# A change to a kernel

A Trainium2 kernel in raw Bass. Each change is traced through the code before it is run; then its result is given, and at the end why.

## The inputs

From the reference program:

~~~python
D_MODEL = 1024
BATCH = 1
SEQ = 2048
DEPTH = 1
DEC_BATCH = 1
DEC_SEQ = 32
PAST_LEN = 2048
CHUNK = 64
CONV_DIM = D_MODEL // 2
CONV_W = 3
N_HEADS = 8
HEAD_DIM = 64
ATT_DIM = N_HEADS * HEAD_DIM
QBLOCK = 128
FORGET_BIAS = 2.0
LN_EPS = 1e-5
ALPHA = (2.0 * DEPTH) ** 0.25
BETA = (8.0 * DEPTH) ** -0.25
IN_COLS = 4 * CONV_DIM + 3 * ATT_DIM + N_HEADS + ATT_DIM + 2 * D_MODEL
kernel_name = "hybrid_shortconv_fox_stream_step"
_drawn_inputs = setup_inputs
def setup_inputs(seed: int = 0) -> dict:
    key = jax.random.key(seed)
    ks = jax.random.split(key, 18)
    n = jax.random.normal
    f32 = jnp.float32
    return {
        "x_prompt": n(ks[0], (BATCH, SEQ, D_MODEL), f32),
        "x_sample": n(ks[1], (DEC_BATCH, DEC_SEQ, D_MODEL), f32),
        "cache_k": n(ks[2], (DEPTH, DEC_BATCH, PAST_LEN, N_HEADS, HEAD_DIM), f32),
        "cache_v": n(ks[3], (DEPTH, DEC_BATCH, PAST_LEN, N_HEADS, HEAD_DIM), f32),
        "cache_logf": jax.nn.log_sigmoid(FORGET_BIAS + n(ks[4], (DEPTH, DEC_BATCH, PAST_LEN, N_HEADS), f32)),
        "state_conv": n(ks[5], (DEPTH, DEC_BATCH, CONV_W - 1, CONV_DIM), f32),
        "ln_in_g": 1.0 + 0.02 * n(ks[6], (D_MODEL,), f32),
        "ln_in_b": 0.02 * n(ks[7], (D_MODEL,), f32),
        "w_in": n(ks[8], (DEPTH, D_MODEL, IN_COLS), f32) * D_MODEL ** -0.5,
        "b_f": FORGET_BIAS + 0.1 * n(ks[9], (DEPTH, N_HEADS), f32),
        "conv_w": n(ks[10], (DEPTH, CONV_W, CONV_DIM), f32) * CONV_W ** -0.5,
        "w_proj_a": n(ks[11], (DEPTH, CONV_DIM, D_MODEL), f32) * (CONV_DIM ** -0.5 * BETA),
        "w_proj_b": n(ks[12], (DEPTH, ATT_DIM, D_MODEL), f32) * (ATT_DIM ** -0.5 * BETA),
        "w_out": n(ks[13], (DEPTH, D_MODEL, D_MODEL), f32) * (D_MODEL ** -0.5 * BETA),
        "ln_g": 1.0 + 0.02 * n(ks[14], (DEPTH, D_MODEL), f32),
        "ln_b": 0.02 * n(ks[15], (DEPTH, D_MODEL), f32),
    }
def setup_inputs(seed=0):
    import zlib
    import numpy as np
    out = dict(_drawn_inputs(seed))
    spreads = {}
    factors = {'cache_k': 6.839,
     'cache_v': 5.028,
     'cache_logf': 8.0,
     'state_conv': 4.178,
     'ln_g': 2.875,
     'ln_b': 2.865}
    for name, (base, spread) in spreads.items():
        noise = np.random.default_rng([zlib.crc32(name.encode()), seed]).standard_normal(out[name].shape)
        drawn = base * np.exp(spread * noise) if base else spread * noise
        out[name] = __import__('jax').numpy.asarray(drawn.astype(out[name].dtype))
    for name, factor in factors.items():
        out[name] = (out[name] * factor).astype(out[name].dtype)
    return out
~~~

## The kernel

This version passes the check below. Parts that the changes do not touch are left out, as marked.

~~~python
from contextlib import ExitStack
import concourse.bass as bass
from concourse import mybir
F32 = mybir.dt.float32
F32R = mybir.dt.float32r
BF16 = mybir.dt.bfloat16
ALU = mybir.AluOpType
ACT = mybir.ActivationFunctionType
AX_X = mybir.AxisListType.X
P = 128
D = 1024
KT = D // P
SEQ = 2048
DEC = 32
# ... lines 15 to 20 left out
H = 8
# ... lines 22 to 26 left out
QW = 512
# ... lines 28 to 33 left out
GT = 696
CK = GT // 2
NG = 3
HK = KT // 2
KINDS = [x for j in range(4) for x in (("A1", j), ("KV", j), ("A2", j), ("QZ", j), ("G", 2 * j), ("G", 2 * j + 1))]
PER = len(KINDS)
NSETS = NG * PER
NPRO = 7
MIXED = (1, 3, 4, 6)
LAST_PROMPT = SEQ - 2 * GT
# ... lines 44 to 52 stand in the diff
          y_prompt, y_sample, k_prompt, v_prompt, logf_prompt, conv_prompt,
          k_sample, v_sample, logf_sample, conv_sample):
# ... lines 55 to 92 left out
    def __call__(self, name, shape, at, dt=F32):
# ... lines 94 to 129 left out
    at = LEAD_PER * (i - LEAD_AT)
# ... lines 131 to 133 left out
    at, u = {}, 0
# ... lines 135 to 139 left out
        for what, before in (("k", 2), ("v", 1)):
# ... lines 141 to 157 left out
def front(nc, held, s, g_out, lead, x_prompt, x_sample, ln_in, w_tiles, w_f, b_f, conv_w, cache_logf, state_conv, ident, causal,
          k_prompt, v_prompt, logf_prompt, conv_prompt, k_sample, v_sample, logf_sample, conv_sample):
    with ExitStack() as ctx:
# ... lines 161 to 163 left out
        wf = sb("wf", [P, KT, P], 5120, F32R)
        raw = [sb("raw0", [P, 2, KT, P], 6144), sb("raw1", [P, 2, KT, P], 46032)]
        xh = sb("xh", [P, NPRO, HK, CK], 8192, F32R)
# ... lines 167 to 170 left out
        ht = sb("ht", [P, KT, GT], 20480)
        xl = sb("xl", [P, NPRO, HK, CK], 26048, F32R)
# ... lines 173 to 178 left out
        wf32 = sb("wf32", [P, KT, H], 49392)
        past_rows = sb("past_rows", [P, NB, H], 49472)
        res = sb("res", [P, 2, 2, GT], 49872)
# ... lines 182 to 196 left out
        power, bias, last_c = small[:, 34:35], small[0:H, 35:36], small[0:H, 36:37]
        edge = small[:, 40:48].rearrange("p (j x) -> p j x", j=CONV // P)
        cw = small[:, 48:60].rearrange("p (j x) -> p j x", j=CONV // P)
        bank_a, bank_b, bank_c, bank_d = pb("a"), pb("b"), pb("c"), pb("d")
        tb = [pb(f"t{i}") for i in range(2)]
        fb = [pb(f"f{i}") for i in range(2)]
        wh, wl = wq[:, 0], wq[:, 1]
# ... lines 204 to 207 left out
        fz, fe, flf, fcum = (scr[0:H, i * GT:(i + 1) * GT] for i in range(4))
        const_in, factors_in, wf_in, past_in = sem("const_in"), sem("factors_in"), sem("wf_in"), sem("past_in")
        factors_turned, factors_done = sem("factors_turned"), sem("factors_done")
        zeroed, wf_hi, wf_lo, wf_sum = sem("zeroed"), sem("wf_hi"), sem("wf_lo"), sem("wf_sum")
        x_in = [sem(f"x_in{i}") for i in range(NBLK)]
        h_out = [sem(f"h_out{i}") for i in range(NBLK)]
        stats_done, aggr_done, var_done, rstd_done, h_done = (
            sem(x) for x in ("stats", "aggr", "var", "rstd", "h_done"))
        turned, t_read = sem("turned"), sem("t_read")
        x_sum, x_hi, x_lo = sem("x_sum"), sem("x_hi"), sem("x_lo")
        raw_in = [sem(f"raw_in{i}") for i in range(2)]
        w_sum, prod = sem("w_sum"), sem("prod")
        w_hi = [sem(f"w_hi{k}") for k in range(NPRO)]
        w_lo = [sem(f"w_lo{k}") for k in range(NPRO)]
        w_kept = {k: sem(f"w_kept{k}") for k in MIXED}
        w_back = {k: sem(f"w_back{k}") for k in MIXED}
        p1_done, c11_done, u2_done, u3_done, c22_done, c21_done, c12_done = (
            sem(x) for x in ("p1_done", "c11", "u2_done", "u3_done", "c22", "c21", "c12"))
# ... lines 226 to 231 left out
        f_done, zl_done, z_done, soft, logf_done, summed, fhi_done, flo_done, lr_out, ck_out = (
            sem(x) for x in ("f_done", "zl", "z_done", "soft", "logf", "summed", "fhi", "flo", "lr_out",
                             "ck_out"))
# ... lines 235 to 238 left out
        uses = turn_uses()
        first_banks = ((tb[0], tb[1], bank_b, bank_c, bank_d, fb[1], bank_a, fb[0]),
                       (tb[0], tb[1], bank_b, bank_c, bank_d, fb[1], fb[0], tb[1]))
        def rows_read(n):
            return uses["norm", n, 1] + 1 if n >= NBLK else uses["first", n // 3, KT - 1] + 1
        ck_all = ck_out, 32 * NG + 80
        BH = slice(CK, GT)
        AH = slice(0, CK)
# ... lines 247 to 263 stand in the diff
            r = raw[i % 2]
            return (r[:, 0, 0:HK], s2[:, :, :], r[:, 0, HK:KT], r[:, 0, 0:HK], r[:, 1, 0:HK], r[:, 1, HK:KT],
# ... lines 266 to 272 stand in the diff
            return 32 * u if u <= 16 else 32 * 16 + 48 * (u - 16)
        def oh_before(n):
# ... lines 275 to 287 left out
        def _(sp):
            def load_x(n):
                at = GT * (n // NBLK) + P * (n % NBLK)
                rows, q = norm_rows(n), x_in[n % NBLK]
                if n >= NBLK:
                    before = n - NBLK if n < NBLK + 3 else n - 3
# ... lines 294 to 348 left out
            def v_split_out(i, n):
# ... lines 350 to 353 left out
                for to, of in (("vh", oh), ("vl", ol)):
                    src = of[:, n % 2, :].bitcast(F32).rearrange("p (a c) -> p a c", a=NBLK)
                    sp.dma_start(s[to][at:at + full, ch].rearrange("(a p) c -> p a c", p=P), src[:, 0:NBLK - 1, :])\
                      .then_inc(oh_out[n % 2], 16)
# ... lines 358 to 364 stand in the diff
                sp.wait_ge(ck_out, 32 * NG)
                sp.wait_ge(lead_ones, 2)
# ... lines 367 to 410 left out
            for i in range(NSETS + 2):
# ... lines 412 to 431 left out
                if kind_of(i - 2) == "A1" and g == NG - 1:
                    sp.wait_ge(u_done, (i - 2) // 6 + 1)
                    ch = channels(i - 2)
                    end = LAST_PROMPT + 2
                    sp.dma_start(conv_prompt[ch, :], U[:, end - 2:end]).then_inc(frames_out, 16)
                    end = LAST_PROMPT + 4 + DEC
# ... lines 438 to 505 left out
            for b in range(NBLK):
                sp.wait_ge(h_out[b], 16 * NG)
# ... lines 508 to 515 left out
        def _(pe):
            def product(i, idx):
# ... lines 518 to 534 stand in the diff
                to = (bank_a, bank_b, bank_a, bank_b, bank_c, bank_d, bank_c)[idx][:, 0:CK]
                for k in range(HK):
                    first = idx in (0, 1, 4, 5) and k == 0
                    skip = not idx in (0, 1, 4, 5)
                    end = k == HK - 1
# ... lines 540 to 545 stand in the diff
                    pe.wait_ge(t_read, u - 1)
                return tb[u % 2]
            def turn_norm(n):
                rows = norm_rows(n)
                pe.wait_ge(h_done, n + 1)
                for half in range(2):
                    to = turn_bank(uses["norm", n, half])
# ... lines 553 to 563 left out
            def turn_rows(what, i, x):
                for half in range(2):
                    to = turn_bank(uses[what, i, half])
                    for b in range(4 * half, min(4 * half + 4, NBLK)):
                        w = min(P, GT - b * P)
                        last = pe.transpose(to[0:w, (b % 4) * P:(b % 4 + 1) * P], res[:, i % 2, x, b * P:b * P + w],
# ... lines 570 to 582 stand in the diff
                            end = n == len(parts) - 1 and k == HK - 1
                            pe.matmul(fb[c][:, 0:CK], wf[:, at + k, :], xh[:, slot, k, :], start=first, stop=False)
                            last = pe.matmul(fb[c][:, 0:CK], wf[:, at + k, :], xl[:, slot, k, :], start=False, stop=end)
                    last.then_inc(f_done, 1)
            def lead_unit(u):
                i, c = UNITS[u]
                w = unit_width(u)
                bank = fb[u % 2]
# ... lines 591 to 603 left out
            pe.transpose(fb[0][:, 0:2 * KT], factor_rows[:, :], eye[0:2 * KT, 0:2 * KT]).then_inc(factors_turned, 1)
            pe.wait_ge(factors_done, 1)
            for n in FIRST[0]:
                pe.wait_ge(h_done, n + 1)
                for c in range(KT):
                    turn_first(0, n, c)
            for n in FIRST[1]:
                pe.wait_ge(h_done, n + 1)
# ... lines 612 to 643 stand in the diff
                if i == NSETS - 1:
                    pe.wait_ge(split, 1)
                    pe.transpose(fb[0][0:2 * NB, 0:P], neg_max[:, :].bitcast(F32), eye[:, :]).then_inc(lead_turned, 1)
                if live:
# ... lines 648 to 654 stand in the diff
                n = norm_at(i, 2)
                if n is not None:
                    turn_norm(n)
                if i % PER == 4 and live:
                    g = i // PER
                    pe.wait_ge(logf_done, g + 1)
                    to = turn_bank(uses["logf", g])
# ... lines 662 to 674 left out
                if live:
                    product(i, 5)
                if live and i % PER == 0:
                    forget(i // PER)
# ... lines 679 to 686 stand in the diff
                    act.wait_ge(raw_in[i % 2], 32 * (i // 2) + 32)
# ... lines 688 to 707 stand in the diff
                    for k in range(HK):
                        c = half * HK + k
                        last = act.activation(ht[:, c, at:at + rows], tb[u % 2][:, k * P:k * P + rows], ACT.Identity,
                                              bias=factors[:, 1, c:c + 1], scale=factors[:, 0, c:c + 1])
                    last.then_inc(t_read, 1)
            def evict_first(batch, c):
                at, w = batch * 3 * P, (3 * P, GT - 3 * P)[batch]
                act.wait_ge(turned, uses["first", batch, c] + 1)
                act.activation(ht[:, c, at:at + w], first_banks[batch][c][:, 0:w], ACT.Identity,
                               bias=factors[:, 1, c:c + 1], scale=factors[:, 0, c:c + 1]).then_inc(t_read, 1)
# ... lines 718 to 736 left out
            def res_free(i):
# ... lines 738 to 744 left out
                if was == "KV":
                    act.wait_ge(ol_done, 4 * r + 1)
                    act.wait_ge(turned, uses["k", i - 2, 1] + 1)
                if was == "A1":
                    act.wait_ge(u_done, r + 1)
                if was == "A2":
# ... lines 751 to 758 stand in the diff
            act.wait_ge(factors_done, 1)
            for c in range(HK):
                evict_first(0, c)
            high_x(0, 0)
            for c in range(HK, KT):
                evict_first(0, c)
# ... lines 765 to 791 stand in the diff
                    high_x(g + 1, 0)
                    high_x(g + 1, 1)
                if kind_of(i - 2) == "A2":
                    act.wait_ge(y2_done, (i - 2) // 6 + 1)
                    high_out(4 * ((i - 2) // 6) + 2, res[:, i % 2, 1, :])
                if live and made(i, 6):
                    high_w(i, 6)
                if live and i % PER == 0:
                    high_x(g, 6)
                if i == 0:
                    act.wait_ge(wf_sum, 1)
                    act.activation(wf[:, HK:KT, 64:64 + H], wf32[:, 0:HK, :], ACT.Copy).then_inc(wf_hi, 1)
                if prev == "KV":
                    n = (i - 1) // 6
                    evict_rows("v", i - 1, 2 * n)
                    act.wait_ge(t_read, uses["v", i - 1, 1] + 1)
                    act.wait_ge(oh_out[1], oh_before(4 * n + 1))
# ... lines 809 to 816 stand in the diff
                if more:
                    high_w(i + 1, 2)
                if kind_of(i - 2) == "KV":
                    evict_rows("k", i - 2, 2 * ((i - 2) // 6) + 1)
                if i == NSETS - 1:
                    act.wait_ge(lead_turned, 1)
                    act.activation(neg_rows[:, :], fb[0][0:2 * NB, 0:P], ACT.Copy).then_inc(rows_done, 1)
                if i == NSETS:
                    act.wait_ge(c22_done, i)
                    act.wait_ge(c21_done, i)
                    act.wait_ge(c11_done, i)
                    act.activation(res[:, b, 1], res[:, b, 1], ACT.Sigmoid).then_inc(act_done, 1)
# ... lines 829 to 834 left out
                if prev == "A2":
                    act.activation(res[:, b, 0, :], res[:, b, 0, :], ACT.Silu).then_inc(act_done, 1)
                if prev == "QZ":
                    act.activation(res[:, b, 1, :], res[:, b, 1, :], ACT.Silu).then_inc(act_done, 1)
                if prev == "G" and i < NSETS:
                    act.activation(res[:, b], res[:, b], ACT.Sigmoid).then_inc(act_done, 1)
                if i == NSETS:
                    act.activation(res[:, b, 0, BH], res[:, b, 0, BH], ACT.Sigmoid).then_inc(act_done, 1)
                if more and made(i + 1, 1):
                    high_w(i + 1, 1)
                if last_of_group(i):
                    high_x(g + 1, 2)
                if more and made(i + 1, 3):
                    high_w(i + 1, 3)
# ... lines 849 to 859 stand in the diff
                if live and i % PER == 4:
                    n = GT if g < NG - 1 else LAST_PROMPT
                    act.wait_ge(summed, g + 1)
                    act.activation(fz[:, 0:n].bitcast(F32R), fcum[:, 0:n], ACT.Copy, scale=-8.0).then_inc(fhi_done, 1)
                    u = uses["logf", g]
# ... lines 865 to 870 left out
                    act.activation(lr[0:w, NBLK - 1, :], tb[u % 2][0:w, full:full + H], ACT.Copy).then_inc(t_read, 1)
                if i in (2 * PER + 6, 2 * PER + 7):
                    if i == 2 * PER + 6:
                        act.wait_ge(h_done, NG * NBLK)
                    for half in range(2):
                        q = 2 * (i - 2 * PER - 6) + half
                        u = uses["past", q]
                        act.wait_ge(turned, u + 1)
                        act.activation(past_c[:, q * 512:(q + 1) * 512], tb[u % 2][0:H, :], ACT.Copy).then_inc(t_read, 1)
                if i == 2 * PER + 10:
                    for half in range(2):
                        act.wait_ge(past_sum, 2 * half + 2)
# ... lines 883 to 889 stand in the diff
                    tail = slice(LAST_PROMPT, LAST_VALID)
                    act.activation(fz[:, tail].bitcast(F32R), fcum[:, tail], ACT.Copy, scale=-8.0).then_inc(fhi_done, 1)
                if more and made(i + 1, 4):
                    high_w(i + 1, 4)
                if last_of_group(i):
                    high_x(g + 1, 4)
# ... lines 896 to 909 left out
        def _(dve):
# ... lines 911 to 925 left out
            def sums_w(i):
                dve.wait_ge(raw_in[i % 2], 32 * (i // 2) + 32)
                dve.wait_ge(*lo_ready(i, 0))
                dve.tensor_tensor(operand(i, 3), operand(i, 0), operand(i, 4), ALU.subtract).then_inc(w_sum, 1)
                dve.tensor_tensor(operand(i, 4), operand(i, 4), operand(i, 5), ALU.add).then_inc(w_sum, 1)
                if i:
                    dve.wait_ge(*lo_ready(i - 1, 1))
                dve.wait_ge(w_sum, 4 * i + 1)
                dve.tensor_tensor(operand(i, 1), operand(i, 5), operand(i, 3), ALU.subtract).then_inc(w_sum, 1)
            def sum_w4(i):
                dve.wait_ge(*lo_ready(i, 2))
                dve.wait_ge(w_sum, 4 * i + 3)
                dve.tensor_tensor(operand(i, 6), operand(i, 2), operand(i, 1), ALU.subtract).then_inc(w_sum, 1)
            def low_w(i, idx):
# ... lines 940 to 947 stand in the diff
                dve.wait_ge(oh_out[n % 2], oh_before(n))
                dve.tensor_tensor(ol[:, n % 2, 0:w], src, oh[:, n % 2, 0:w].bitcast(F32), ALU.subtract).then_inc(ol_done, 1)
# ... lines 950 to 1021 left out
            dve.memset(wf[:, 0:HK, :].bitcast(F32), 0.0).then_inc(zeroed, 1)
            dve.memset(wf[:, HK:KT, :].bitcast(F32), 0.0).then_inc(zeroed, 1)
# ... lines 1024 to 1028 left out
            def last_sum(g):
                dve.wait_ge(*x_ready(g, 2))
                dve.wait_ge(x_sum, 4 * g + 3)
# ... lines 1032 to 1078 stand in the diff
                    low_out(4 * r2, res[:, b, 0, :])
                    low_out(4 * r2 + 1, rb[:, :, :].rearrange("p a c -> p (a c)"))
                if kind2 == "A2":
                    gated(i - 2)
# ... lines 1083 to 1093 stand in the diff
                read_units(lead_units(i, 0, 2))
                if live and made(i, 6):
# ... lines 1096 to 1105 stand in the diff
                    sums_w(i + 1)
                if last_of_group(i):
                    low_x(g + 1, 0)
# ... lines 1109 to 1116 stand in the diff
                    low_out(4 * r2 + 2, res[:, b, 1, :])
                if kind2 == "A1":
                    taps(i - 2)
                if n is not None:
                    stat(n)
                if last_of_group(i):
# ... lines 1123 to 1133 stand in the diff
                    whole_max()
                if i == 2 * PER + 12:
# ... lines 1136 to 1138 left out
                if more:
                    low_w(i + 1, 2)
# ... lines 1141 to 1156 left out
                if g < NG - 1 and i % PER == 20:
                    for b in range(3, NBLK):
                        dve.wait_ge(h_out[b], 16 * (g + 2))
                    dve.wait_ge(t_read, rows_read(NBLK * (g + 2) - 1))
                    dve.tensor_tensor(tmp[0], upper[:, :, BH], lower[:, :, BH], ALU.subtract).then_inc(x_sum, 1)
                if g < NG - 1 and i % PER == 21:
                    dve.tensor_tensor(lower[:, :, BH], lower[:, :, BH], lower[:, :, AH], ALU.subtract).then_inc(x_sum, 1)
                if g < NG - 1 and i % PER == 22:
                    dve.wait_ge(x_sum, 4 * (g + 1) + 2)
                    dve.tensor_tensor(tmp[1], upper[:, :, BH], lower[:, :, BH], ALU.subtract).then_inc(x_sum, 1)
                if live and i % PER == 1:
# ... lines 1168 to 1174 stand in the diff
                    dve.scalar_tensor_tensor(out=flf, in0=fz, scalar=0.0, in1=fe, op0=ALU.min, op1=ALU.subtract)\
                       .then_inc(logf_done, 1)
# ... lines 1177 to 1180 left out
                    dve.tensor_tensor_scan(fcum[:, 0:n], ones[:, 0:1].broadcast_to([H, n]), flf[:, 0:n], last_c[:, :] if g else 0.0,
                                           ALU.mult, ALU.add).then_inc(summed, 1)
                    dve.wait_ge(summed, g + 1)
                    dve.tensor_copy(last_c[:, :], fcum[:, n - 1:n]).then_inc(last_done, 1)
# ... lines 1185 to 1204 left out
                if i == 2 * PER + 13:
# ... lines 1206 to 1213 left out
                    dve.scalar_tensor_tensor(out=fe[:, tail].bitcast(F32R), in0=fcum[:, tail], scalar=-8.0, in1=fz[:, tail],
                                             op0=ALU.mult, op1=ALU.subtract).then_inc(past_lo, 2)
        @block.gpsimd
        def _(pool):
# ... lines 1218 to 1221 left out
            pool.memset(power[:, :], -0.5).then_inc(zeroed, 1)
            pool.memset(rb[:, NBLK - 1, :], 0.0).then_inc(zeroed, 1)
# ... lines 1224 to 1230 stand in the diff
            pool.memset(piece_max[:, :, :], -3e38).then_inc(lead_ones, 1)
            pool.wait_ge(*ck_all)
            pool.memset(v0[0][:, :, HD:P].bitcast(F32), 1.0).then_inc(lead_ones, 1)
            for idx in (0, 2, 5):
                pool.wait_ge(w_lo[idx], NSETS - 1)
# ... lines 1236 to 1240 left out
            for idx in (0, 2, 5):
                pool.wait_ge(w_lo[idx], NSETS)
            pool.memset(qm1[HD:HD + 4, :].bitcast(F32), 1.0).then_inc(lead_ones, 1)
def project(pe, out, parts):
    for i, (w_hi, w_lo, x_hi, x_lo) in enumerate(parts):
        pe.matmul(out, w_hi, x_hi, start=(i == 0), stop=False)
        pe.matmul(out, w_hi, x_lo, start=False, stop=False)
        last = pe.matmul(out, w_lo, x_hi, start=False, stop=(i == len(parts) - 1))
# ... lines 1249 to 1283 left out
def prompt_attention(nc, held, s, g_out, lead, causal):
    st_ = Stage()
    with ExitStack() as ctx:
        _, pb, sem = tools(nc, ctx, held, "at")
# ... lines 1288 to 1292 left out
        RING = 4
# ... lines 1294 to 1424 left out
        def tensor(pe):
            def scores(h, b, st):
# ... lines 1427 to 1440 left out
                bank = s_bank[st % RING]
# ... lines 1442 to 1462 left out
            def unit(h, b, u, bank):
                i, c = units[u]
                end = min((c + 1) * QW, (i + 1) * P)
# ... lines 1466 to 1495 left out
        def upper(act, h, b, q):
# ... lines 1497 to 1500 left out
        st_.upper = upper
# ... lines 1502 to 1532 left out
        def vector(dve, sam):
# ... lines 1534 to 1540 left out
            def unit(h, u, bank):
# ... lines 1542 to 1547 left out
                else:
                    dve.tensor_tensor_reduce(out=bank[:, 0:width], in0=bank[:, 0:width], in1=wide_mask[:, QW - width:QW],
                                             scale=1.0, scalar=-3e38, op0=ALU.add, op1=ALU.max,
# ... lines 1551 to 1596 left out
        def scale(pool, h, b, q):
# ... lines 1598 to 1606 left out
        def lower(pool, h, b, q):
# ... lines 1608 to 1610 left out
        st_.scale, st_.gate, st_.lower = scale, gate, lower
# ... lines 1612 to 1628 left out
def sample_attention(nc, held, s, att, cache_k, cache_v, blocks):
    me = Stage()
    with ExitStack() as ctx:
# ... lines 1632 to 1638 left out
        NP = PAST // PIECE
# ... lines 1640 to 1691 left out
        me.turns_read, me.rows_read, me.gates_done = (pl_done, NT), (rows_done, 2), (y_done, 4)
# ... lines 1693 to 1754 left out
        def scalar(act, mrg):
# ... lines 1756 to 1761 left out
            def exps(c):
                for g in range(2):
                    act.activation(probs[:, g, piece(c)], probs[:, g, piece(c)], ACT.Exp, scale=SCALE,
                                   bias=shift[:, g:g + 1]).then_inc(exped, 1)
# ... lines 1766 to 1974 left out
def merge(nc, held, s, g_out, att, sam, wpa_tiles, wpb_tiles):
    me = Stage()
    with ExitStack() as ctx:
        _, pb, sem = tools(nc, ctx, held, "mg")
        sb = Place(nc, "mg")
        YT = CONV // P
        UNIT = YT * CH
        names = ("yah", "yal", "ybh", "ybl")
        at = {(0, "yah"): 22528, (0, "yal"): 44096, (0, "ybh"): 45760, (0, "ybl"): 47424}
# ... lines 1984 to 1987 left out
        w_hi = [sb(f"w_hi{i}", [P, 2 * YT, P], (27648, 20480, 18432, 49872)[i], F32R) for i in range(4)]
        w_lo = [sb(f"w_lo{i}", [P, 2 * YT, P], (28672, 21504, 19456, 50896)[i], F32R) for i in range(4)]
# ... lines 1990 to 1998 left out
        w_hi_done, w_lo_done, proj_done = sem("w_hi"), sem("w_lo"), sem("proj")
# ... lines 2000 to 2037 left out
        def high_w(act, t, b):
            n = 4 * t + b
            act.wait_ge(w_in[b % 2], 32 * (n // 2) + 32)
            if n in (2, 3):
                act.wait_ge(*sam.all_values)
            if n == 3:
                act.wait_ge(sam.scored, 2 * sam.NP + 2)
            if t:
                act.wait_ge(proj_done, IT * t - 3 + b)
            act.activation(w_hi[b][:, :, :], raw[b % 2][:, :, :], ACT.Copy).then_inc(w_hi_done, 1)
        def low_w(dve, t, b):
            dve.wait_ge(w_hi_done, 4 * t + b + 1)
            dve.tensor_tensor(w_lo[b][:, :, :], raw[b % 2][:, :, :], w_hi[b][:, :, :].bitcast(F32), ALU.subtract)\
                .then_inc(w_lo_done, 1)
        me.high_w, me.low_w = high_w, low_w
# ... lines 2053 to 2115 left out
        w_hi = [sb(f"w_hi{k}", [P, D], 44096 if k == 0 else 46144 if k == 1 else (k - 2) * 2 * D, F32R) for k in range(KT)]
        w_lo = [sb(f"w_lo{k}", [P, D], 45120 if k == 0 else 22528 if k == 1 else (k - 2) * 2 * D + D, F32R) for k in range(KT)]
# ... lines 2118 to 2140 left out
            sem("w_hi"), sem("w_lo"), sem("m_hi"), sem("m_lo"), sem("proj"))
# ... lines 2142 to 2197 left out
        def high_w(act, k):
            act.wait_ge(w_in[k % 2], 16 * (k // 2) + 16)
            act.wait_ge(*mrg.chunk_done(0 if k < 2 else 1 if k < 5 else 2))
            act.activation(w_hi[k][:, :], raw[k % 2][:, :], ACT.Copy).then_inc(w_hi_done, 1)
        def low_w(dve, k):
            dve.wait_ge(w_hi_done, k + 1)
            dve.tensor_tensor(w_lo[k][:, :], raw[k % 2][:, :], w_hi[k][:, :].bitcast(F32), ALU.subtract).then_inc(w_lo_done, 1)
# ... lines 2205 to 2209 left out
        me.high_w, me.low_w, me.low = high_w, low_w, low
# ... lines 2211 to 2367 left out
    at = [x + P * j for j in range(4) for x in (xa, c, za, b)]
# ... lines 2369 to 2401 left out
~~~

## The check

Each version is built for the chip and then run in the instruction-level simulator with its race detector on. The run must end, and the outputs must be finite and agree with the reference within bounds. A version can fail by a data race, a semaphore race, a deadlock, NaN or inf, wrong values, a read of memory that it has not written, or a refusal by the build. The simulator fills memory that was never written with NaN and refuses most reads of bytes that still belong to an earlier tile. The race detector takes semaphore waits and drains, with what follows from them, as order. Queue order serves between TensorE's matmuls and transposes, except in the row-tile case below; on another engine it does not order a compute instruction's write after an earlier compute instruction's read, whatever the distance. It also counts as data races, when nothing orders them, two engines on one PSUM bank and 32-partition quadrant, reads included; two matmuls from different row tiles of one tiling mode into one bank and quadrant; and two Pool instructions in which different Q7 cores both read or both write the same 16 partitions, the cores being counted from each operand's start partition. A wait on an engine's compute instruction covers its earlier compute instructions. Most reads of SBUF or PSUM bytes last written under another tensor's name are refused, padding included.

## Change 1, to the kernel above

~~~diff
--- before.py
+++ after.py
@@ -44,9 +44,11 @@
 LAST_VALID = T - 2 * GT
 NBLK = 6
 NORM_AT = (9, 10, 11, 15, 16, 17)
-DVE_X0 = (0, 2, 4, 1, 3, 5, 6)
+RAW_X = NPRO
+DVE_X0 = (0, 2, RAW_X, 6, 4, 1, 3, 5)
 DVE_X = (0, 1, 2, 3, 4, 5, 6)
-HIGH_X0 = (0, 2, 4, 3, 1, 5, 6)
+HIGH_X0 = (0, 2, RAW_X, 6, 4, 3, 1, 5)
+PLAIN = ((0, 0), (2, 2), (6, 0), (5, 2), (0, 5), (2, 6), (6, 5), (5, 6))
 HIGH_X = (0, 1, 2, 3, 4, 5, 6)
 def build(nc, x_prompt, x_sample, cache_k, cache_v, cache_logf, state_conv, ln_in, w_tiles, w_f, b_f,
           conv_w, wpa_tiles, wpb_tiles, w_out, ln_out, ident, causal, blocks,
@@ -247,17 +249,22 @@
         def made(i, idx):
             return i < PER or idx not in MIXED
         def hi_ready(i, idx):
-            return w_hi[idx], i + 1
+            return w_hi[idx], i + (2 if idx == 6 else 1)
         def lo_ready(i, idx):
-            return (w_lo[idx], i + 1) if made(i, idx) else (w_back[idx], 16 * (i - PER + 1))
+            return (w_lo[idx], i + (2 if idx == 6 else 1)) if made(i, idx) else (w_back[idx], 16 * (i - PER + 1))
         def done(i, idx):
+            before, i = len(PLAIN), i - 1
+            if i < 0:
+                return {0: 5, 2: 6, 6: 7, 5: 8}[idx]
             if idx == NPRO - 1:
-                return min(NPRO * (i + 1) + 2, NPRO * NSETS)
+                return before + min(NPRO * (i + 1) + 2, NPRO * (NSETS - 1))
             if i == 0:
-                return (1, 4, 2, 5, 3, 6)[idx]
-            return NPRO * i + idx if idx < 2 else NPRO * i + idx + 1
+                return before + (1, 4, 2, 5, 3, 6)[idx]
+            return before + (NPRO * i + idx if idx < 2 else NPRO * i + idx + 1)
+        def x_before(g):
+            return NPRO * g + (1 if g else 0)
         def x_ready(g, k):
-            return x_lo, NPRO * g + (DVE_X if g else DVE_X0).index(k) + 1
+            return x_lo, x_before(g) + (DVE_X if g else DVE_X0).index(k) + 1
         def x_row(n):
             return first_slots[n] if n < NBLK else x_slots[n % 3]
         def operand(i, idx):
@@ -266,7 +273,11 @@
                     r[:, 0, HK:KT])[idx]
         def x_source(k):
             return (ht[:, 0:HK, AH], tmp[1], ht[:, HK:KT, AH], tmp[0], ht[:, 0:HK, BH], ht[:, HK:KT, AH],
-                    ht[:, HK:KT, BH])[k]
+                    ht[:, HK:KT, BH], ht[:, 0:HK, BH])[k]
+        def x_slot(k):
+            return 5 if k == RAW_X else k
+        def gate_row(g, c):
+            return 64 * c if g else 0
         def x_in_total(n):
             return 16 * (n // NBLK + 1) + (32 if n == NG * NBLK - 1 else 0)
         def rb_total(u):
@@ -358,7 +369,7 @@
                     sp.dma_start(s[to][at + full:at + full + rest, ch], src[0:rest, NBLK - 1, :])\
                       .then_inc(oh_out[n % 2], 16)
             def load_lead():
-                sp.wait_ge(x_lo, NPRO * NG)
+                sp.wait_ge(x_lo, x_before(NG))
                 sp.wait_ge(ol_done, 4 * 9 + 2)
                 for to, of in ((km0, s["kh"]), (qm0, s["qh"])):
                     sp.dma_start(to[0:HD, :].bitcast(F32), of[0:HD, 0:SEQ]).then_inc(lead_in, 16)
@@ -518,17 +529,19 @@
                 if i % PER == 0:
                     pe.wait_ge(*x_ready(i // PER, idx))
                 pe.wait_ge(*lo_ready(i, idx))
-                if idx == 0 and i:
+                if idx == 0:
                     pe.wait_ge(c11_done, i)
-                if idx == 1 and i:
-                    pe.wait_ge(u3_done, i)
+                if idx == 1 and i == 1:
+                    pe.wait_ge(c22_done, 1)
+                if idx == 1 and i > 1:
+                    pe.wait_ge(u3_done, i - 1)
                 if idx == 2:
-                    pe.wait_ge(p1_done, i + 1)
+                    pe.wait_ge(p1_done, i)
                 if idx == 3:
-                    pe.wait_ge(u2_done, i + 1)
-                if idx == 4 and i:
+                    pe.wait_ge(u2_done, i)
+                if idx == 4:
                     pe.wait_ge(c12_done, i)
-                if idx == 5 and i:
+                if idx == 5:
                     pe.wait_ge(c21_done, i)
                 if idx == 6:
                     pe.wait_ge(c22_done, i + 1)
@@ -540,6 +553,17 @@
                     pe.matmul(to, wh[:, idx, k, :], xh[:, idx, k, :], start=first, stop=False, skip_group_check=skip)
                     pe.matmul(to, wh[:, idx, k, :], xl[:, idx, k, :], start=False, stop=False, skip_group_check=skip)
                     last = pe.matmul(to, wl[:, idx, k, :], xh[:, idx, k, :], start=False, stop=end, skip_group_check=skip)
+                last.then_inc(prod, 1)
+            def plain(n):
+                w, x = PLAIN[n]
+                to = (bank_a, bank_d, bank_c, bank_b)[n // 2][:, 0:CK]
+                pe.wait_ge(w_lo[w], 1)
+                pe.wait_ge(*x_ready(0, RAW_X if x == 5 else x))
+                for k in range(HK):
+                    first, end = n % 2 == 0 and k == 0, n % 2 == 1 and k == HK - 1
+                    pe.matmul(to, wh[:, w, k, :], xh[:, x, k, :], start=first, stop=False)
+                    pe.matmul(to, wh[:, w, k, :], xl[:, x, k, :], start=False, stop=False)
+                    last = pe.matmul(to, wl[:, w, k, :], xh[:, x, k, :], start=False, stop=end)
                 last.then_inc(prod, 1)
             def turn_bank(u):
                 if u >= 2:
@@ -570,13 +594,13 @@
                                             eye[:, :])
                     last.then_inc(turned, 1)
             def forget(g):
-                if g == 0:
-                    pe.wait_ge(wf_lo, 2)
-                for k in (0, 2, 3, 6):
+                if g < 2:
+                    pe.wait_ge(wf_lo, 3 if g else 1)
+                for k in (0, 2, 3 if g else RAW_X, 6):
                     pe.wait_ge(*x_ready(g, k))
                 if g:
                     pe.wait_ge(z_done, 2 * g)
-                for c, parts in enumerate((((0, 0), (2, HK)), ((3, 0), (6, HK)))):
+                for c, parts in enumerate((((0, 0), (2, HK)), ((3 if g else 5, 0), (6, HK)))):
                     for n, (slot, at) in enumerate(parts):
                         for k in range(HK):
                             first = n == 0 and k == 0
@@ -612,32 +636,34 @@
                 for c in range(KT - 1):
                     pe.wait_ge(t_read, uses["first", 0, c if c < 6 else 7] + 1)
                     turn_first(1, n, c)
-            product(0, 0)
+            plain(0)
             pe.wait_ge(t_read, uses["first", 1, 1] + 1)
             for n in FIRST[1]:
                 turn_first(1, n, KT - 1)
-            for i in range(NSETS + 2):
+            for n in range(1, len(PLAIN)):
+                plain(n)
+            forget(0)
+            for i in range(1, NSETS + 2):
                 live = i < NSETS
                 if live:
-                    if i:
-                        product(i, 0)
+                    product(i, 0)
                     if kind_of(i - 2) == "KV":
                         pe.wait_ge(c12_done, i - 1)
                         turn_rows("k", i - 2, 0)
-                    if i == 0:
+                    if i == 1:
                         product(i, 2)
                         product(i, 4)
                     product(i, 1)
                 for u in lead_units(i, 0, 1):
                     lead_unit(u)
-                if 1 <= i <= NSETS:
+                if 1 < i <= NSETS:
                     product(i - 1, 6)
                 for u in lead_units(i, 1, 2):
                     lead_unit(u)
                 if kind_of(i - 1) == "KV":
                     pe.wait_ge(c21_done, i)
                     turn_rows("v", i - 1, 1)
-                if live and i:
+                if live and i > 1:
                     product(i, 2)
                 for u in lead_units(i, 2, 3):
                     lead_unit(u)
@@ -648,7 +674,7 @@
                     product(i, 3)
                 for u in lead_units(i, 3, 4):
                     lead_unit(u)
-                if live and i:
+                if live and i > 1:
                     product(i, 4)
                 for u in lead_units(i, 4, 5):
                     lead_unit(u)
@@ -679,8 +705,10 @@
         @block.scalar
         def _(act):
             def high_w(i, idx):
-                if i:
+                if i > 1 or i and idx not in (1, 3, 4):
                     act.wait_ge(prod, done(i - 1, idx))
+                if i == 0 and idx == 6:
+                    act.wait_ge(prod, done(0, 6))
                 if i and idx in MIXED:
                     act.wait_ge(w_kept[idx], 16 * i)
                 if idx == 0:
@@ -688,20 +716,28 @@
                 if idx in (1, 3, 4, 6):
                     act.wait_ge(w_sum, 4 * i + {3: 1, 4: 2, 1: 3, 6: 4}[idx])
                 act.activation(wh[:, idx], operand(i, idx), ACT.Copy).then_inc(w_hi[idx], 1)
+            def high_plain_w():
+                act.activation(wh[:, 6], operand(0, 4), ACT.Copy).then_inc(w_hi[6], 1)
+            def plain_out(n, bank, to, signal):
+                act.wait_ge(prod, n)
+                act.activation(to, bank[:, 0:CK], ACT.Copy).then_inc(signal, 1)
             def high_x(g, k):
+                if g == 0 and k == 5:
+                    act.wait_ge(prod, done(0, 6))
+                    act.wait_ge(f_done, 2)
                 if g:
                     act.wait_ge(prod, done(PER * g - 1, k))
                 if k in (0, 2):
                     act.wait_ge(t_read, rows_read(NBLK * g + NBLK - 1) if g else uses["first", 0, KT // 2 - 1 if k == 0 else KT - 1] + 1)
-                if k == 6:
+                if k in (6, RAW_X):
                     act.wait_ge(t_read, rows_read(NBLK * g + NBLK - 1))
                 if k in (1, 3, 4, 5):
                     act.wait_ge(x_sum, 4 * g + {3: 1, 4: 2, 1: 3, 5: 4}[k])
-                act.activation(xh[:, k], x_source(k), ACT.Copy).then_inc(x_hi, 1)
+                act.activation(xh[:, x_slot(k)], x_source(k), ACT.Copy).then_inc(x_hi, 1)
             def evict_norm(n):
                 rows, at = norm_rows(n), (n % NBLK) * P
                 if n >= NBLK and n % NBLK == 0:
-                    act.wait_ge(x_lo, NPRO * (n // NBLK))
+                    act.wait_ge(x_lo, x_before(n // NBLK))
                 for half in range(2):
                     u = uses["norm", n, half]
                     act.wait_ge(turned, u + 1)
@@ -751,8 +787,8 @@
                     act.wait_ge(y2_done, r + 1)
             def copy_p1(i):
                 act.wait_ge(prod, done(i, 0))
-                if i:
-                    act.wait_ge(u3_done, i)
+                if i > 1:
+                    act.wait_ge(u3_done, i - 1)
                 act.activation(p1[:, :], bank_a[:, 0:CK], ACT.Copy).then_inc(p1_done, 1)
             act.wait_ge(factors_turned, 1)
             act.activation(factors[:, :, :], fb[0][:, 0:2 * KT].rearrange("p (a k) -> p a k", a=2), ACT.Copy).then_inc(factors_done, 1)
@@ -765,27 +801,45 @@
             high_w(0, 0)
             high_x(0, 2)
             high_w(0, 2)
+            high_plain_w()
+            high_w(0, 5)
             for c in range(KT):
                 evict_first(1, c)
+            high_x(0, RAW_X)
+            high_x(0, 6)
+            act.wait_ge(zeroed, 2)
+            act.wait_ge(wf_in, 48)
+            act.activation(wf[:, :, 0:H], wf32[:, :, :], ACT.Copy).then_inc(wf_hi, 1)
+            high_w(0, 3)
             high_w(0, 4)
             high_w(0, 1)
-            copy_p1(0)
+            act.wait_ge(h_out[NBLK - 1], 16)
+            plain_out(2, bank_a, res[:, 0, 0, AH], c11_done)
+            high_w(1, 0)
+            high_w(1, 2)
             high_x(0, 4)
             high_x(0, 3)
             high_x(0, 1)
-            high_w(0, 3)
-            high_w(0, 5)
+            plain_out(6, bank_c, res[:, 0, 0, BH], c12_done)
+            high_w(0, 6)
+            high_w(1, 4)
+            copy_p1(1)
+            high_w(1, 1)
+            high_w(1, 3)
             high_x(0, 5)
-            act.wait_ge(zeroed, 2)
-            act.wait_ge(wf_in, 48)
-            act.activation(wf[:, :, 0:H], wf32[:, :, :], ACT.Copy)
-            act.activation(wf[:, 0:HK, 64:64 + H], wf32[:, 0:HK, :], ACT.Copy, scale=-1.0).then_inc(wf_hi, 1)
-            for i in range(NSETS + 2):
+            high_w(1, 5)
+            for i in range(1, NSETS + 2):
                 g, r, live = i // PER, i // 6, i < NSETS
                 more = i + 1 < NSETS
                 prev, b = kind_of(i - 1), (i - 1) % 2
-                if live and i:
+                if live and i > 1:
                     copy_p1(i)
+                if i == 2:
+                    act.wait_ge(f_done, 2)
+                    act.activation(wf[:, 0:HK, 64:64 + H], wf32[:, 0:HK, :], ACT.Copy, scale=-1.0).then_inc(wf_hi, 1)
+                if i == 3:
+                    act.wait_ge(wf_sum, 1)
+                    act.activation(wf[:, HK:KT, 64:64 + H], wf32[:, 0:HK, :], ACT.Copy).then_inc(wf_hi, 1)
                 if more:
                     high_w(i + 1, 0)
                 if last_of_group(i):
@@ -809,8 +863,6 @@
                     flat = rb[:, :, :].rearrange("p a c -> p (a c)")
                     act.activation(oh[:, 1, :], flat, ACT.Copy).then_inc(oh_done, 1)
                 if live:
-                    if i == 0:
-                        act.wait_ge(h_out[NBLK - 1], 16)
                     res_free(i)
                     act.wait_ge(prod, done(i, 2))
                     act.activation(res[:, i % 2, 0, AH], bank_a[:, 0:CK], ACT.Copy).then_inc(c11_done, 1)
@@ -849,11 +901,11 @@
                 if last_of_group(i):
                     high_x(g + 1, 3)
                 if live and i % PER == 1:
-                    act.wait_ge(x_lo, NPRO * g + (4 if g else 5))
+                    act.wait_ge(x_lo, x_before(g) + (4 if g else 7))
                     act.wait_ge(x_sum, 4 * g + 4)
                     for c in range(2):
                         act.wait_ge(f_done, 2 * g + c + 1)
-                        act.activation(fcum[:, c * CK:(c + 1) * CK], fb[c][64 * c + 32:64 * c + 32 + H, 0:CK], ACT.Copy).then_inc(zl_done, 1)
+                        act.activation(fcum[:, c * CK:(c + 1) * CK], fb[c][gate_row(g, c) + 32:gate_row(g, c) + 32 + H, 0:CK], ACT.Copy).then_inc(zl_done, 1)
                 n = norm_at(i, 2)
                 if n is not None:
                     evict_norm(n)
@@ -883,7 +935,7 @@
                         at = slice(half * PAST // 2, (half + 1) * PAST // 2)
                         if half == 0:
                             act.wait_ge(f_done, 2 * NG)
-                            act.wait_ge(x_lo, NPRO * NG)
+                            act.wait_ge(x_lo, x_before(NG))
                         act.activation(past_h[half][:, :].bitcast(F32R), past_c[:, at], ACT.Copy, scale=-8.0).then_inc(past_hi, 1)
                 if i == 2 * PER + 12:
                     act.wait_ge(summed, NG + 1)
@@ -940,8 +992,14 @@
                 dve.wait_ge(*hi_ready(i, idx))
                 dve.tensor_tensor(wl[:, idx], operand(i, idx), wh[:, idx].bitcast(F32), ALU.subtract).then_inc(w_lo[idx], 1)
             def low_x(g, k):
-                dve.wait_ge(x_hi, NPRO * g + (HIGH_X if g else HIGH_X0).index(k) + 1)
-                dve.tensor_tensor(xl[:, k], x_source(k), xh[:, k].bitcast(F32), ALU.subtract).then_inc(x_lo, 1)
+                dve.wait_ge(x_hi, x_before(g) + (HIGH_X if g else HIGH_X0).index(k) + 1)
+                dve.tensor_tensor(xl[:, x_slot(k)], x_source(k), xh[:, x_slot(k)].bitcast(F32), ALU.subtract).then_inc(x_lo, 1)
+            def low_plain_w():
+                dve.wait_ge(w_hi[6], 1)
+                dve.tensor_tensor(wl[:, 6], operand(0, 4), wh[:, 6].bitcast(F32), ALU.subtract).then_inc(w_lo[6], 1)
+            def plain_out(n, bank, to, signal):
+                dve.wait_ge(prod, n)
+                dve.tensor_copy(to, bank[:, 0:CK]).then_inc(signal, 1)
             def low_out(n, src):
                 w = NBLK * P if n % 4 == 1 else GT
                 dve.wait_ge(oh_done, n + 1)
@@ -1032,47 +1090,66 @@
                 dve.tensor_tensor(upper[:, :, AH], upper[:, :, AH], tmp[1], ALU.subtract).then_inc(x_sum, 1)
             def second_sum(i):
                 dve.wait_ge(prod, done(i, 1))
-                dve.wait_ge(p1_done, i + 1)
-                if i:
-                    dve.wait_ge(c12_done, i)
+                dve.wait_ge(p1_done, i)
+                dve.wait_ge(c12_done, i)
                 dve.tensor_tensor(u2[:, :], bank_b[:, 0:CK], p1[:, :], ALU.add).then_inc(u2_done, 1)
+            lower, upper = ht[:, 0:HK], ht[:, HK:KT]
             low_x(0, 0)
             low_w(0, 0)
             low_x(0, 2)
             low_w(0, 2)
-            lower, upper = ht[:, 0:HK], ht[:, HK:KT]
+            low_plain_w()
+            low_w(0, 5)
+            dve.wait_ge(w_lo[6], 1)
             sums_w(0)
+            low_x(0, RAW_X)
+            low_x(0, 6)
+            dve.wait_ge(wf_hi, 1)
+            dve.tensor_tensor(wf[:, :, 32:32 + H], wf32[:, :, :], wf[:, :, 0:H].bitcast(F32), ALU.subtract).then_inc(wf_lo, 1)
+            low_w(0, 3)
+            low_w(0, 4)
+            low_w(0, 1)
             for b in range(3):
                 dve.wait_ge(h_out[b], 16)
-            dve.wait_ge(t_read, rows_read(NBLK - 1))
+            dve.wait_ge(*x_ready(0, RAW_X))
             dve.tensor_tensor(tmp[0], upper[:, :, BH], lower[:, :, BH], ALU.subtract).then_inc(x_sum, 1)
             dve.tensor_tensor(lower[:, :, BH], lower[:, :, BH], lower[:, :, AH], ALU.subtract).then_inc(x_sum, 1)
             dve.wait_ge(x_sum, 2)
             dve.tensor_tensor(tmp[1], upper[:, :, BH], lower[:, :, BH], ALU.subtract).then_inc(x_sum, 1)
+            sum_w4(0)
+            dve.wait_ge(h_out[NBLK - 1], 16)
+            plain_out(4, bank_d, res[:, 0, 1, AH], c21_done)
+            low_w(1, 0)
+            low_w(1, 2)
+            low_w(0, 6)
+            sums_w(1)
             low_x(0, 4)
-            low_w(0, 4)
+            low_w(1, 4)
+            plain_out(8, bank_b, res[:, 0, 1, BH], c22_done)
             low_x(0, 1)
-            low_w(0, 1)
+            low_w(1, 1)
             low_x(0, 3)
-            low_w(0, 3)
-            second_sum(0)
+            low_w(1, 3)
+            second_sum(1)
             last_sum(0)
-            for i in range(NSETS + 2):
+            sum_w4(1)
+            low_x(0, 5)
+            for i in range(1, NSETS + 2):
                 g, live = i // PER, i < NSETS
                 more = i + 1 < NSETS
                 kind2, b, r2 = kind_of(i - 2), i % 2, (i - 2) // 6
-                if i == 0:
-                    low_x(0, 5)
                 if live:
                     low_w(i, 5)
-                if i == 0:
-                    dve.wait_ge(wf_hi, 1)
-                    dve.tensor_tensor(wf[:, :, 32:32 + H], wf32[:, :, :], wf[:, :, 0:H].bitcast(F32), ALU.subtract)
+                if i == 2:
+                    dve.wait_ge(wf_hi, 2)
                     dve.tensor_tensor(wf[:, 0:HK, 96:96 + H], wf[:, 0:HK, 0:H].bitcast(F32), wf32[:, 0:HK, :], ALU.subtract)\
                        .then_inc(wf_lo, 1)
-                    dve.wait_ge(wf_lo, 1)
+                    dve.wait_ge(wf_lo, 2)
                     dve.tensor_tensor(wf32[:, 0:HK, :], wf32[:, 0:HK, :], wf32[:, HK:KT, :], ALU.add).then_inc(wf_sum, 1)
-                    sum_w4(0)
+                if i == 3:
+                    dve.wait_ge(wf_hi, 3)
+                    dve.tensor_tensor(wf[:, HK:KT, 96:96 + H], wf32[:, 0:HK, :], wf[:, HK:KT, 64:64 + H].bitcast(F32),
+                                      ALU.subtract).then_inc(wf_lo, 1)
                 if kind2 == "A1":
                     frames(i - 2)
                 if kind2 == "KV":
@@ -1083,11 +1160,11 @@
                 if kind2 == "QZ":
                     low_out(4 * r2 + 3, res[:, b, 0, :])
                 n = norm_at(i, 0)
-                if 1 <= i <= NSETS:
+                if 1 < i <= NSETS:
                     dve.wait_ge(prod, done(i - 1, 6))
                     dve.wait_ge(c11_done, i)
                     dve.tensor_tensor(res[:, (i - 1) % 2, 0, BH], bank_c[:, 0:CK], u2[:, :], ALU.add).then_inc(c12_done, 1)
-                if live and i:
+                if live and i > 1:
                     second_sum(i)
                 if first_of_group(i):
                     low_x(g, 5)
@@ -1096,10 +1173,6 @@
                     low_w(i, 6)
                 if live and i % PER == 0:
                     low_x(g, 6)
-                if i == 0:
-                    dve.wait_ge(wf_hi, 2)
-                    dve.tensor_tensor(wf[:, HK:KT, 96:96 + H], wf32[:, 0:HK, :], wf[:, HK:KT, 64:64 + H].bitcast(F32),
-                                      ALU.subtract).then_inc(wf_lo, 1)
                 if more:
                     low_w(i + 1, 0)
                 if more and made(i + 1, 1):
@@ -1109,8 +1182,7 @@
                 read_units(lead_units(i, 2, 3))
                 if live:
                     dve.wait_ge(prod, done(i, 3))
-                    if i:
-                        dve.wait_ge(c22_done, i)
+                    dve.wait_ge(c22_done, i)
                     dve.tensor_tensor(u3[:, :], bank_b[:, 0:CK], p1[:, :], ALU.add).then_inc(u3_done, 1)
                 read_units(lead_units(i, 3, 4))
                 if kind2 == "A2":
@@ -1123,11 +1195,9 @@
                     low_x(g + 1, 1)
                     low_x(g + 1, 2)
                 if live:
-                    if i == 0:
-                        dve.wait_ge(h_out[NBLK - 1], 16)
                     res_free(i)
                     dve.wait_ge(prod, done(i, 4))
-                    dve.wait_ge(u3_done, i + 1)
+                    dve.wait_ge(u3_done, i)
                     dve.tensor_tensor(res[:, b, 1, BH], bank_c[:, 0:CK], u3[:, :], ALU.add).then_inc(c22_done, 1)
                 read_units(lead_units(i, 4, 5))
                 if i == NSETS - 2:
@@ -1168,7 +1238,7 @@
                     for c in range(2):
                         at = slice(c * CK, (c + 1) * CK)
                         dve.wait_ge(zl_done, 2 * g + c + 1)
-                        dve.scalar_tensor_tensor(out=fz[:, at], in0=fb[c][64 * c:64 * c + H, 0:CK], scalar=bias[:, :], in1=fcum[:, at],
+                        dve.scalar_tensor_tensor(out=fz[:, at], in0=fb[c][gate_row(g, c):gate_row(g, c) + H, 0:CK], scalar=bias[:, :], in1=fcum[:, at],
                                                  op0=ALU.add, op1=ALU.add).then_inc(z_done, 1)
                 if live and i % PER == 3:
                     dve.wait_ge(soft, 3 * g + 3)
@@ -1224,7 +1294,7 @@
             pool.wait_ge(zeroed, 4)
             for n in range(NG * NBLK):
                 inverse_std(n)
-            pool.wait_ge(x_lo, NPRO * NG)
+            pool.wait_ge(x_lo, x_before(NG))
             for t in (km0, qm0):
                 pool.memset(t[HD:HD + 4, :].bitcast(F32), 1.0).then_inc(lead_ones, 1)
             pool.wait_ge(lead_ones, 2)
~~~

### Trace

1. Hunks in order.
- Constants: `RAW_X = 7`, eight-entry `DVE_X0` and `HIGH_X0`, and `PLAIN`, the eight (weight, x) pairs of set 0.
- `hi_ready`, `lo_ready`, `done`, `x_before`, `x_ready`: renumber `w_hi[6]`, `w_lo[6]`, `prod`, `x_lo`.
- `x_source`, `x_slot`, `gate_row`: the raw x goes to slot 5 of `xh`/`xl`, and gate rows move for g = 0.
- SP `load_lead`: new `x_lo` total.
- PE `product`: every count of c11, u3, p1, u2, c12, c21 drops by one. New `plain(n)` writes banks a, d, c, b.
- PE `forget`: slot 5 replaces 3 for g = 0, with new `wf_lo` counts.
- PE main: `plain(0)`, the last turns, `plain(1..7)`, `forget(0)`, and the loop starts at 1.
- ACT: guards in `high_w` and `high_x`, new `high_plain_w` and `plain_out`, a rewritten prologue, and wf copies moved to i = 2 and 3.
- DVE: `low_plain_w`, `plain_out`, a rewritten prologue, and wf parts at i = 2 and 3.
- Pool: new `x_lo` total.

2. `prod` counts. The plain products give 1 to 8. Weight 0 is last read at n = 4 (count 5), weight 2 at n = 5 (6), slot 6 at n = 6 (7), weight 5 at n = 7 (8). `{0: 5, 2: 6, 6: 7, 5: 8}` agrees.
Set 1 then runs 0, 2, 4, 1, 3, 5 as 9 to 14, and `8 + (1, 4, 2, 5, 3, 6)[idx]` gives the same. Set 2 has product 0 at 15, product 1 at 16 and set 1's product 6 at 17 = 8 + 7 + 2. The last total is 8 + 7·(NSETS − 1), which the `min` gives. The numbering holds.

3. `x_lo` order. DVE issues 0, 2, RAW, 6, 4, 1, 3, then 5, and that is `DVE_X0`. ACT issues 0, 2, RAW, 6, 4, 3, 1, 5, and that is `HIGH_X0`. Group 0 has eight, so `x_before(1)` = 8 and `x_before(3)` = 22.

4. Does set 1 read x before it is made, now that `x_ready` is waited only when `i % PER == 0`? `product(1, 4)` waits `w_lo[4]` ≥ 2, and `low_w(1, 4)` follows `low_x(0, 4)` on DVE. `low_w(1, 1)` follows `low_x(0, 1)`, `low_w(1, 3)` follows `low_x(0, 3)`, and `low_w(1, 5)` follows `low_x(0, 5)`. A wait on an engine's compute instruction covers its earlier compute instructions, so each slot is filled.

5. Are raw operands overwritten too soon? `sums_w(0)` overwrites `operand(0, 4)`, which `high_plain_w` and `low_plain_w` read. `dve.wait_ge(w_lo[6], 1)` comes first, and `low_plain_w` waited `w_hi[6]`. The sum that rewrites `lower[:, :, BH]` follows `dve.wait_ge(*x_ready(0, RAW_X))`. `sums_w(1)` rewrites s2 after `low_w(0, 6)` waited `w_hi[6]` ≥ 2, which needs `w_sum` 4 and so `sum_w4(0)`. These orders are present.

6. Slot reuse. `high_w(0, 6)` waits prod 7, after n = 2 and n = 6. `high_x(0, 5)` waits prod 7 and `f_done` 2, since `forget(0)` also reads slot 5. Both are sound.

7. Deadlock in the prologue? ACT's `high_w(0, 6)` needs prod 7 and `w_sum` 4, and DVE gives the latter in `sum_w4(0)` before it waits `w_hi[6]` ≥ 2. `high_w(1, 4)` needs `w_sum` 6, from `sums_w(1)`, which follows `low_w(0, 6)`. `copy_p1(1)` needs prod 9; `product(1, 0)` needs c11 ≥ 1 and `w_lo[0]` ≥ 2, both given earlier. `second_sum(1)` needs prod 12, and `product(1, 1)` needs c22 ≥ 1, from DVE's earlier `plain_out(8, ...)`. No cycle shows. The SP lines that store `w_kept` are left out.

8. PSUM banks at the start. `first_banks[1]` is (tb0, tb1, bank_b, bank_c, bank_d, fb1, fb0, tb1), so batch 1 with c = 4 turns into bank_d. ACT reads it in `evict_first(1, 4)`: `first_banks[batch][c][:, 0:w]`, with w = 696 − 384 = 312 columns.
`plain(2)` and `plain(3)` write `bank_d[:, 0:CK]`, 348 columns, all 128 partitions, in the same bank. What makes `plain(2)` follow that read?

9. PE's waits up to `plain(2)`, besides those on `const_in`, `factors_in`, `factors_done` and `h_done`:
- the batch 1 turns wait on batch 0's evictions (`uses["first", 0, ...] + 1`);
- `plain(0)` waits `w_lo[0]` ≥ 1 and `x_lo` ≥ 1;
- `pe.wait_ge(t_read, uses["first", 1, 1] + 1)` covers evictions c = 0 and 1 of batch 1;
- `plain(1)` waits `w_lo[2]` ≥ 1 and `x_lo` ≥ 2;
- `plain(2)` = (6, 0) waits `w_lo[6]` ≥ 1 and `x_lo` ≥ 1.

10. Does any of these imply `evict_first(1, 4)`? ACT's order is `high_w(0, 0)`, `high_x(0, 2)`, `high_w(0, 2)`, `high_plain_w()`, `high_w(0, 5)`, and only then `for c in range(KT): evict_first(1, c)`. `w_lo[6]` = 1 comes from `low_plain_w`, which waits only `w_hi[6]` ≥ 1, an ACT instruction before the evictions. DVE has waited for nothing later by then.
`plain(3)` = (5, 2) waits `w_lo[5]` ≥ 1, again from before the evictions. The `t_read` wait stops at c = 1, while c = 2, 3 and 4 are still to come on ACT. Nothing orders the read of bank_d before the write.

11. The other banks. Bank_a holds only batch 0's c = 6, evicted before `high_w(0, 0)`, which `w_lo[0]` covers. `plain(4)` (bank_c) waits `x_ready(0, RAW_X)`, and `high_x(0, RAW_X)` stands after all eight evictions. `plain(6)` (bank_b) and `forget(0)` (fb0, fb1) come after that wait. Only bank_d is uncovered. The old first products of set 0 went to bank_a twice and then to bank_c behind `x_ready(0, 4)`, so bank_d was not reached early.

12. The Trainium skill's PSUM page says that a TensorE write and a ScalarE read of one bank and quadrant must be kept apart by a semaphore, since the hardware does not arbitrate. Here they even touch the same bytes: a matmul with `start` true overwrites turned rows that ACT may still have to read.

13. The remainder. For g = 0 the gate rows are 0 to 7 and 32 to 39 of both banks, matching `wf[:, :, 0:H]` and `32:32 + H`. The later wf parts are ready before `forget(1)` waits `wf_lo` ≥ 3. Operands are legal: PSUM is read only by ACT and DVE.

14. Weighing: counts, slots and waits otherwise fit together. The unordered write of bank_d by `plain(2)` against `evict_first(1, 4)` has no ordering wait on any schedule, and a race detector going by waits should report it early. Wrong values would be only a timing-dependent consequence. The forecast is a data race.

Verdict before the run: it fails with a data race (chance of passing: 5 in 100).

### Result

The version failed with a data race.

~~~text
PsumBankConflict: PSUM bank conflict (core 0): PE WRITE(fr_d) and the earlier Activation READ(fr_d) both use PSUM bank 3, partitions 0-31, and nothing orders them: the earlier instruction is Activation instruction #20 and engine PE is only synchronized with Activation instructions through #17.
Prior Instruction I-9339 : ACT Activation wait:S[fr_turned]>=13 out=[dt.float32@fr_ht_70_set+3168:[[5568, 128], [1, 312]]] in=[dt.float32@fr_d_set:[[512, 128], [1, 312]], dt.float32@fr_factors_84_set+12:[[16, 128], [1, 1]], dt.float32@fr_factors_84_set+4:[[16, 128], [1, 1]], 0] func=ActivationFunctionType.Identity  update:S[fr_t_read]++1
Current Instruction I-1642 :  PE Matmult wait:S[fr_x_lo]>=1 out=[dt.float32@fr_d_set:[[512, 128], [1, 348]]] in=[dt.float32r@fr_xh_65_set:[[9744, 128], [1, 348]], dt.float32r@fr_wq_72_set+3072:[[7168, 128], [1, 128]]] start_tensor_calc=True stop_tensor_calc=False tile_size=(128, 128) tile_position=(0, 0) 
~~~

## Trying a fix

Step 10 found this fault. PE WRITE(fr_d) is `plain(2)`, 348 columns; Activation #20, waiting fr_turned>=13, is `evict_first(1, 4)`, reading 312. PE is synchronized only through #17, the c = 1 eviction. A repair can order `plain(2)` after c = 4; waiting there leaves `plain(1)` free.

~~~diff
--- before.py
+++ after.py
@@ -642,4 +642,6 @@
                 turn_first(1, n, KT - 1)
             for n in range(1, len(PLAIN)):
+                if n == 2:
+                    pe.wait_ge(t_read, uses["first", 1, 4] + 1)
                 plain(n)
             forget(0)
~~~

`evict_first(1, 4)` raises `t_read` on completion, so the wait puts both `plain(2)` and `plain(3)` after the read of bank_d. It cannot close a cycle: PE has issued all batch 1 turns by then, and ACT reaches that eviction without needing a plain product. Banks c and b are already covered by `x_ready(0, RAW_X)`. The remaining risk is a second fault in the renumbered waits, or in left-out SP lines that the first message hid. Chance of passing: 72 in 100.

The patched version passed the check.

The run confirms that the one wait closes the race, and no second fault showed; the patched version was not run on a chip. The patch cures the fault and keeps the whole change: only `plain(2)` and the PE work behind it wait, and `plain(1)` stays free. In the printed code, no other bank needs mending. Whether `plain(2)` is held up at all was not measured.

## Why change 1 failed

The deciding rule, in the message and in the Trainium skill's PSUM page, is that two engines on one bank and quadrant need a semaphore between them. In the kernel before the change, set 0 first reached bank_d in product 5, behind `x_ready(0, 5)`, far after the evictions.

A chip could be harmed too, where the two accesses meet in time or the matmul comes first: that page says the hardware does not arbitrate, and here the matmul also overwrites bytes that may still have to be read. No run on a chip is shown.

The trace in hindsight. The forecast was right, by the right cause. Steps 8 to 10 decided it, and they hold.

Step 1 is false where it says that every count of c11, u3, p1, u2, c12 and c21 drops by one. Only u3, p1 and u2 drop (i to i − 1, i + 1 to i, i + 1 to i); c11, c12 and c21 keep i and lose only the `i` guard. Nothing later rests on it.

Step 7 left the `w_kept` stores on SP open, since those lines are left out. The pass of the patched version, which adds only the one wait, settles that doubt in the simulator and bears out the counts of steps 2 to 6 and the coverage of the other banks in step 11.

To carry over. When products are moved ahead of evictions into shared PSUM banks, list for each bank its last reader on another engine, and check that the new first write waits, directly or through a chain, for that read or for a later compute instruction of the same engine, and not only for an earlier one.
